# A change to a kernel

A Trainium2 kernel in raw Bass. Each change is traced through the code before it is run; then its result is given, and at the end why.

## The inputs

From the reference program:

~~~python
D_MODEL = 1024
BATCH = 1
SEQ = 512
DEPTH = 2
GRID_W = 64
N_MIXERS = 2
NA_HEADS = 16
NA_HEAD_DIM = D_MODEL // NA_HEADS
NA_KH = 8
NA_KW = 16
DA_HEADS = 8
DA_HEAD_DIM = D_MODEL // (2 * DA_HEADS)
Q_BLOCK = 128
T5_BUCKETS = 32
T5_MAX_DIST = 128
D_FF = 2816
CONV_WIDTH = 3
PLE_DIM = 256
N_NORMS = 5
N_A_LAYERS = (DEPTH + 1) // 2
N_B_LAYERS = DEPTH // 2
EPS = 1e-6
DEPTH_2 = 1
CHUNK = 64
HEAD_DIM = 64
N_MIX_HEADS = D_MODEL // HEAD_DIM
MLA_HEADS = N_MIX_HEADS // 4
RWKV_HEADS = (N_MIX_HEADS - MLA_HEADS) // 2
GDN_HEADS = N_MIX_HEADS - MLA_HEADS - RWKV_HEADS
RWKV_WIDTH = RWKV_HEADS * HEAD_DIM
MLA_WIDTH = MLA_HEADS * HEAD_DIM
GDN_WIDTH = GDN_HEADS * HEAD_DIM
MIX_WIDTH = RWKV_WIDTH + MLA_WIDTH + GDN_WIDTH
RWKV_DECAY_LORA = 64
RWKV_ICLR_LORA = 64
RWKV_GATE_LORA = 128
RWKV_GN_EPS = 64e-5
MLA_NOPE_DIM = 64
MLA_ROPE_DIM = 32
MLA_QK_DIM = MLA_NOPE_DIM + MLA_ROPE_DIM
MLA_V_DIM = HEAD_DIM
MLA_Q_LORA = 256
MLA_KV_LORA = 128
ROPE_BASE = 10000.0
def setup_inputs(seed=0):
    out = dict(first_inputs(seed))
    for name, value in second_inputs(seed + 1).items():
        if name != "x":
            out[name + "_2"] = value
    return out
def setup_inputs(seed=0):
    import zlib
    import numpy as np
    out = dict(_drawn_inputs(seed))
    spreads = {}
    factors = {'t5_table': 3.665,
     'ffn_conv_b': 3.503,
     'rwkv_w2_2': 8.0,
     'rwkv_a0_2': 8.0,
     'rwkv_k_k_2': 2.976,
     'rwkv_k_a_2': 2.774,
     'rwkv_gn_g_2': 8.0,
     'rwkv_gn_b_2': 53.357,
     'mla_q_norm_g_2': 8.0,
     'mla_w_uq_2': 2.777,
     'mla_kv_norm_g_2': 8.0,
     'mla_q_qk_g_2': 8.0,
     'mla_k_qk_g_2': 8.0,
     'gdn_o_norm_g_2': 7.171,
     'ln_ffn_g_2': 4.636,
     'rwkv_r_k_2': 2.807}
    for name, (base, spread) in spreads.items():
        noise = np.random.default_rng([zlib.crc32(name.encode()), seed]).standard_normal(out[name].shape)
        drawn = base * np.exp(spread * noise) if base else spread * noise
        out[name] = jnp.asarray(drawn.astype(out[name].dtype))
    for name, factor in factors.items():
        out[name] = (out[name] * factor).astype(out[name].dtype)
    return out
~~~

## The kernel

This version passes the check below. Parts that the changes do not touch are left out, as marked.

~~~python
import math
from collections import namedtuple
from contextlib import ExitStack
import numpy as np
import concourse.bass as bass
from concourse import mybir
F32 = mybir.dt.float32
F32R = mybir.dt.float32r
I32 = mybir.dt.int32
ALU = mybir.AluOpType
ACT = mybir.ActivationFunctionType
AX = mybir.AxisListType
LN_EXP = "natural_log_exp_and_others"
P = 128
S = 512
TT = S // P
# ... lines 17 to 33 left out
CHUNK = 64
NCH = S // CHUNK
MIX_T = 3
MLA_HEADS, MLA_QK, MLA_NOPE, MLA_ROPE = 4, 96, 64, 32
# ... lines 38 to 71 left out
def constants():
# ... lines 73 to 85 left out
    for lv in range(6):
# ... lines 87 to 98 left out
    pair = np.zeros((P, 3, P), np.float32)
# ... lines 100 to 107 left out
def mla_constants():
# ... lines 109 to 118 left out
    half = MLA_ROPE // 2
# ... lines 120 to 129 left out
class Program:
    def __init__(self, nc, ctx, dram):
        self.nc, self.dram = nc, dram
        self.sb = lambda name, shape, dt=F32: ctx.enter_context(nc.sbuf_tensor(name, shape, dt))
# ... lines 134 to 136 left out
        self.H = self.sb("H", [P, DT, S])
# ... lines 138 to 148 left out
    def c(self, name, rows=slice(0, P)):
        at, n = CONSTS[name]
        return self.const[rows, at:at + n]
    def p(self, name, j=0, rows=slice(0, P)):
        return self.par[rows, PARAMS[name] + j:PARAMS[name] + j + 1]
    def refill(self, sp, n, after=0):
# ... lines 155 to 167 left out
class Stage:
# ... lines 169 to 186 left out
    def ps(self, name, shape):
# ... lines 188 to 573 left out
def neighborhood(k, st, sp_, banks, sb, rhs, out):
# ... lines 575 to 587 left out
    t_ps = banks[:, 5:7, :].rearrange("p h (n q) -> p (h n) q", q=P)
# ... lines 589 to 596 left out
    def slot(t, h):
        return 2 * (t % 2) + h
    def half(h):
        return slice(64 * h, 64 * h + 64)
# ... lines 601 to 728 left out
    def vector(dve):
# ... lines 730 to 779 left out
        for j in range(DT):
            dve.wait_ge(sp_.rhs_rounded, j + 1)
            dve.scalar_tensor_tensor(out=sp_.lo(rhs[j]), in0=k.X[:, j, :], scalar=k.p("g00", j), in1=sp_.hi(rhs[j]).bitcast(F32),
                                     op0=ALU.mult, op1=ALU.subtract).then_inc(sp_.rhs_split, 1)
# ... lines 784 to 819 left out
    def scalar(act):
        def round_ahead(tile):
            sp_.round_chunk(act, 0, AT[tile] + SLOTS)
        def exponentials(t):
            for h in range(2):
                act.wait_ge(maxed, 2 * t + h + 1)
                for b in range(NB):
                    act.activation(e[:, slot(t, h), b, :], e[:, slot(t, h), b, :], ACT.Exp, bias=nmax[:, slot(t, h), b:b + 1],
                                   accum_out=tot[:, slot(t, h), b:b + 1]).then_inc(exped, 1)
        def weights_out(t, h):
# ... lines 830 to 832 left out
            act.activation(et[:, h, :, :], t_ps[:, :, :], ACT.Copy).then_inc(t_free, 1)
        def values_out(t):
# ... lines 835 to 837 left out
            act.activation(vt[:, :, :], t_ps[:, :, :], ACT.Copy).then_inc(t_free, 1)
# ... lines 839 to 889 left out
def differential(k, st, sp_, banks, sb, rhs, out, at, rhs_at):
# ... lines 891 to 908 left out
    heads = sb("heads", [P, 2, S])
# ... lines 910 to 914 left out
    t_ps = banks[:, 5, :].rearrange("p (t s) -> p t s", s=P)
# ... lines 916 to 935 left out
    def half(m):
        return slice(64 * m, 64 * m + 64)
# ... lines 938 to 1059 left out
    def vector(dve):
# ... lines 1061 to 1076 left out
        def split_qk(c):
            kind, h = ORDER[c]
            if kind < 2:
                dve.wait_ge(qk_rounded, ROUNDED.index(c) + 1)
                dve.tensor_tensor(lo[kind][:, h % 2, :], (qb, kb)[kind][:, h % 2, :], hi[:, 2 * kind + h % 2, :].bitcast(F32), ALU.subtract).then_inc(qk_split, 1)
# ... lines 1082 to 1110 left out
        def heads_lo(h):
            dve.wait_ge(out_rounded, h + 1)
            dve.tensor_tensor(sp_.lo(out[h]), heads[:, h % 2, :], sp_.hi(out[h]).bitcast(F32), ALU.subtract).then_inc(out_split, 1)
# ... lines 1114 to 1148 left out
    def scalar(act):
# ... lines 1150 to 1158 left out
        def weights_out(n):
# ... lines 1160 to 1162 left out
            act.activation(wt[:, n % LAG_O, :, :], t_ps, ACT.Copy).then_inc(t_free, 1)
        def values_out(h):
# ... lines 1165 to 1167 left out
            act.activation(vt[:, :, :], t_ps, ACT.Copy).then_inc(t_free, 1)
# ... lines 1169 to 1176 left out
        def head_out(h):
# ... lines 1178 to 1181 left out
            act.activation(heads[:, h % 2, :], o_ps, ACT.Copy).then_inc(o_out, 1)
            act.wait_ge(o_out, h + 1)
            act.activation(sq[:, h % 2, :], heads[:, h % 2, :], ACT.Square).then_inc(squared, 1)
        def round_head(h):
            act.wait_ge(normed, h + 1)
            act.activation(sp_.hi(out[h]), heads[:, h % 2, :], ACT.Copy).then_inc(out_rounded, 1)
# ... lines 1188 to 1232 left out
    def lo_x(dve, j):
        dve.wait_ge(sp_.rhs_rounded, rhs_at + j + 1)
        dve.scalar_tensor_tensor(out=sp_.lo(rhs[j]), in0=k.X[:, j, :], scalar=k.p("g10", j), in1=sp_.hi(rhs[j]).bitcast(F32),
                                 op0=ALU.mult, op1=ALU.subtract).then_inc(sp_.rhs_split, 1)
# ... lines 1237 to 1242 left out
def layer_tail(k, st, sp_, banks, pt, sb, layer, wo_slot, one, two, att, nxt):
# ... lines 1244 to 1281 left out
    def slot(norm, j):
# ... lines 1283 to 1290 left out
    def tensor(pe):
        def weights(c):
            pe.wait_ge(k.chunk_split, g0 + c + 1)
        def wo(pe, j, first, end):
# ... lines 1295 to 1298 left out
            for b in range(first, end):
                mm = sp_.multiply(pe, banks[:, j % 4, :], WO + j, b, wo_slot[b], b == 0, b == DT - 1)
                if j == DT - 1 and b == 3:
                    for pair in range(3):
                        pe.wait_ge(s["wo_gathered"], pair + 1)
# ... lines 1304 to 1375 left out
        for pair in range(2):
            pe.wait_ge(s["out_gathered"], pair + 1)
# ... lines 1378 to 1382 left out
        for pair in range(2, 4):
            pe.wait_ge(s["out_gathered"], pair + 1)
# ... lines 1385 to 1407 left out
    def scalar(act):
# ... lines 1409 to 1422 left out
        def normed(norm, j):
            act.wait_ge(s["added"], DT * norm + j + 1)
            act.activation(sp_.hi(slot(norm, j)), k.X[:, j, :], ACT.Copy, scale=k.p(gains[norm][1], j)).then_inc(sp_.rhs_rounded, 1)
# ... lines 1426 to 1488 left out
    def vector(dve):
        def split_embedding(at, n):
            for b in range(PLE_T):
                dve.wait_ge(s["pt_rounded"], n + b + 1)
                dve.tensor_tensor(sp_.lo(at[b]), pt[:, b, :], sp_.hi(at[b]).bitcast(F32),
                                  ALU.subtract).then_inc(s["pt_split"], 1)
        def lo(norm, j):
            dve.wait_ge(sp_.rhs_rounded, RHS + (DT if norm == 0 else 2 * DT + FT) + j + 1)
            dve.scalar_tensor_tensor(out=sp_.lo(slot(norm, j)), in0=k.X[:, j, :], scalar=k.p(gains[norm][1], j),
                                     in1=sp_.hi(slot(norm, j)).bitcast(F32), op0=ALU.mult,
                                     op1=ALU.subtract).then_inc(sp_.rhs_split, 1)
# ... lines 1500 to 1545 left out
        def gather(pair):
            dve.wait_ge(s["out_squared"], 2 * pair + 2)
            dve.tensor_tensor(k.H[:, 2 * pair, :], k.H[:, 2 * pair, :], k.H[:, 2 * pair + 1, :], ALU.add).then_inc(s["out_gathered"], 1)
# ... lines 1549 to 1586 left out
def layers(k):
    with Stage(k, "l") as st:
# ... lines 1589 to 1597 left out
        def under(prefix, ctx):
            return lambda name, shape, dt=F32: ctx.enter_context(k.nc.sbuf_tensor(f"{prefix}_{name}", shape, dt))
# ... lines 1600 to 1641 left out
def mixer_inputs(k, pi, kr, bi, ki, pc, rows2, cols):
    order = in2_order()
    shifted = [c for c in range(IN_T) if order[c] not in (MISC, G_GATE, G_GATE + 1, G_GATE + 2, M_Q, M_Q + 1, M_KV)]
    with Stage(k, "in2") as st:
# ... lines 1646 to 1673 left out
        with k.nc.Block() as block:
# ... lines 1675 to 1678 left out
            def _(pe):
# ... lines 1680 to 1687 left out
                def key_sums(i):
                    pe.wait_ge(s["kk_squared"], i + 1)
                    pe.wait_ge(s["ln_done"], i) if i else pe.wait_ge(s["gates"], 2 * MIX_T)
                    pe.matmul(bank_a, k.c("heads"), sq, start=True, stop=True).then_inc(s["ss_done"], 1)
                def bonus_sums(i):
# ... lines 1693 to 1695 left out
                    pe.matmul(bank_c, k.c("heads"), pi[:, R_K + i, :], start=True, stop=True).then_inc(s["bs_done"], 1)
# ... lines 1697 to 1702 left out
                def delta_sums(n):
# ... lines 1704 to 1708 left out
                    pe.matmul(side[:, n % 2, :], k.c("heads"), sqs[n % 3], start=True, stop=True).then_inc(s["g_ss_done"], 1)
# ... lines 1710 to 1846 left out
            def _(dve):
# ... lines 1848 to 1873 left out
                def decays(i):
# ... lines 1875 to 1880 left out
                    dve.tensor_tensor(ld, cw, ld, ALU.subtract).then_inc(s["cum"], 1)
# ... lines 1882 to 1905 left out
                def decay_sums():
# ... lines 1907 to 1914 left out
                    dve.tensor_tensor(gl.rearrange("p (c l) -> p c l", l=CHUNK),
                                      g3[:, :, CHUNK - 1:CHUNK].broadcast_to([6, NCH, CHUNK]), g3, ALU.subtract).then_inc(s["gl_done"], 1)
# ... lines 1917 to 1950 left out
                dve.wait_ge(s["bank_free"], IN_T)
        k.g += IN_T
def chunk_operators(k, pi, bi, kr, ki, mt, n0, pc, el, rows, cols):
    U8 = 2 * TT
    LV = 5
    HALF = TT * CHUNK
# ... lines 1957 to 1963 stand in the diff
        wu = st.sb("wu", [P, U8, P])
        di = st.sb("di", [P, NCH, CHUNK])
        akr = st.sb("akr", [P, 2, U8, 2, CHUNK])
        v_tok = st.sb("v_tok", [P, 2, TT, P])
        b_tok = st.sb("b_tok", [P, TT, P])
        ki_tok = st.sb("ki_tok", [P, TT, P])
# ... lines 1970 to 1980 stand in the diff
        DIAG = ((0, 0), (1, 1)), ((0, 1), (1, 0))
        def delta(i):
            return i >= MIX_T
        def bank(i, n):
            if i == 0 and n < 6:
                n = (n + 4) % 6
# ... lines 1987 to 1994 left out
            return el[:, i - MIX_T, :] if delta(i) else pc[:, i, :]
        def b_of(i):
            return v_tok[:, i % 2, :, :] if delta(i) else b_tok[:, :, :]
        def tiles(x):
            return x.rearrange("p (t s) -> p t s", s=P)
        def units(bk):
# ... lines 2001 to 2006 stand in the diff
            return mask.unsqueeze(1).broadcast_to([P, n, CHUNK])
        def level(lv):
            return k.c("levels")[:, lv * CHUNK:(lv + 1) * CHUNK]
        def chunk_of(t, c):
            return slice(t * P + c * CHUNK, t * P + c * CHUNK + CHUNK)
        with k.nc.Block() as block:
            @block.tensor
            def _(pe):
                def turn(src, bk, done):
                    for t in range(TT):
                        mm = pe.transpose(units(bk)[:, t, :], src(t), k.c("ident"))
                    mm.then_inc(s[done], 1)
                def by_keys(lhs, rhs, banks, cols):
                    for t in range(TT):
                        for pair in DIAG:
                            for h, c in pair:
                                mm = pe.matmul(ps[half(c), banks[h], t * cols:(t + 1) * cols], lhs(h, t, c), rhs(h, t, c), start=True, stop=True)
                    return mm
                def setup_rows(i):
# ... lines 2026 to 2028 left out
                    elif i == MIX_T + 1:
                        pe.wait_ge(s["ar_out"], 2 * MIX_T + 2)
                    else:
                        pe.wait_ge(s["a_out"], 2 * i)
                    pe.matmul(ps[:, bank(i, 0), :], bb, rows[1][64:70, :], start=True, stop=True).then_inc(s["bb_done"], 1)
                    if i < MIX_T + 2:
                        pe.wait_ge(s["key_out"], (3, 5)[i - MIX_T])
                    else:
                        pe.wait_ge(s["ar_out"], 2 * i - 1)
                    pe.matmul(ps[:, bank(i, 1), :], bb, rows[2][64:70, :], start=True, stop=True).then_inc(s["bb_done"], 1)
                def setup_tokens(i):
                    if delta(i):
# ... lines 2041 to 2043 left out
                        else:
                            pe.wait_ge(s["ar_out"], 2 * i)
# ... lines 2046 to 2055 left out
                    else:
                        if i == 0:
                            pe.wait_ge(s["a_out"], 2)
# ... lines 2059 to 2063 left out
                        if i == 0:
                            pe.wait_ge(s["ar_out"], 1)
# ... lines 2066 to 2068 left out
                def setup_a(i):
# ... lines 2070 to 2080 left out
                    by_keys(lambda h, t, c: kr[half(h), i % MIX_T, t, 0, c * CHUNK:(c + 1) * CHUNK],
                            lambda h, t, c: keys(i)[half(h), chunk_of(t, c)], (bank(i, n), bank(i, n + 1)), CHUNK).then_inc(s["a_ps"], 1)
                def setup_ar(i):
# ... lines 2084 to 2089 left out
                    pe.wait_ge(s["a_out"], 2 * i + 1)
                    by_keys(lambda h, t, c: keys(i)[half(h), chunk_of(t, c)],
                            lambda h, t, c: kr[half(h), i % MIX_T, t, :, c * CHUNK:(c + 1) * CHUNK], (bank(i, n), bank(i, n + 1)), P).then_inc(s["ar_ps"], 1)
                def setup_akr(i):
                    if i:
                        pe.wait_ge(s["a_out"], 2 * i + 2)
                        pe.wait_ge(s["ar_out"], 2 * i + 1)
                    else:
                        pe.wait_ge(s["ar_out"], 2)
                        pe.wait_ge(s["tok_out"], 1)
                    by_keys(lambda h, t, c: ki[half(h), i, chunk_of(t, c)],
                            lambda h, t, c: kr[half(h), i, t, :, c * CHUNK:(c + 1) * CHUNK], (bank(i, 6), bank(i, 7)), P).then_inc(s["akr_ps"], 1)
                def setup_x1(i):
                    pe.wait_ge(s["ar_out"], 2 * i + 2)
# ... lines 2104 to 2106 left out
                    for u in range(U8):
                        h, t = divmod(u, TT)
                        for c in range(2):
                            mm = pe.matmul(compact(bank(i, 8))[half(c), u, :], akr[half(c), i % 2, u, 0, :], v_tok[half(c), i % 2, t, half(h)],
                                           start=True, stop=True)
                    mm.then_inc(s["x1_ps"], 1)
                def setup_keys(i):
# ... lines 2114 to 2116 left out
                    else:
                        pe.wait_ge(s["a_out"], 2 * (i + 1) + 2)
                    turn(lambda t: keys(i)[:, t * P:t * P + P], key_bank(i, 0), "keys_turned")
                    pe.wait_ge(s["scaled"], 2 * i + 2)
                    if i == 2:
                        pe.wait_ge(s["ar_out"], 2 * (i + 1) + 1)
                    turn(lambda t: ki[:, i, t * P:t * P + P], key_bank(i, 1), "keys_turned")
                def finish_wu(i):
                    pe.wait_ge(s["u_out"], LV * (i + 1))
                    if not delta(i):
                        pe.wait_ge(s["x1_out"], i + 1)
                    if i:
                        pe.wait_ge(s["yn_out"], 2 * i)
                    for t in range(TT):
# ... lines 2131 to 2137 stand in the diff
                    for t in range(TT):
                        for pair in DIAG:
                            for c, h in pair:
                                pe.matmul(ps[half(h), F0 + c, t * CHUNK:(t + 1) * CHUNK], wu[half(c), TT * h + t, 0:64], ar[half(c), i % 2, TT * h + t, 1, :],
                                          start=True, stop=True)
                    if not delta(i):
                        pe.wait_ge(s["key_out"], 2 * i + 1)
                    for t in range(TT):
                        for pair in DIAG:
                            for c, h in pair:
                                mm = pe.matmul(ps[half(h), F0 + c, HALF + t * 64:HALF + (t + 1) * 64], wu[half(c), TT * h + t, 0:64],
                                               b_of(i)[half(c), t, half(h)], start=True, stop=True)
                    mm.then_inc(s["qm_ps"], 1)
                def finish_yn(i):
# ... lines 2152 to 2155 left out
                    for t in range(TT):
                        for pair in DIAG:
                            if not delta(i):
                                for c, h in pair:
                                    pe.matmul(ps[half(h), F0 + c, t * CHUNK:(t + 1) * CHUNK], v_tok[half(c), i % 2, t, half(h)], akr[half(c), i % 2, TT * h + t, 1, :],
                                              start=True, stop=False)
                            for c, h in pair:
                                pe.matmul(ps[half(h), F0 + c, t * CHUNK:(t + 1) * CHUNK], wu[half(c), TT * h + t, 64:128], ar[half(c), i % 2, TT * h + t, 1, :],
                                          start=delta(i), stop=True)
                    for t in range(TT):
                        for pair in DIAG:
                            if not delta(i):
                                for c, h in pair:
                                    pe.matmul(ps[half(h), F0 + c, HALF + t * 64:HALF + (t + 1) * 64], ki_tok[half(c), t, half(h)], v_tok[half(c), i % 2, t, half(h)],
                                              start=True, stop=False)
                            for c, h in pair:
# ... lines 2172 to 2177 stand in the diff
                    if lv:
                        pe.wait_ge(s["u_out"], n)
                    else:
# ... lines 2181 to 2212 stand in the diff
                        setup_akr(0)
                    invert_p(i, 0)
                    if i:
                        finish_qm(i - 1)
                    else:
                        setup_x1(0)
# ... lines 2219 to 2240 stand in the diff
                    if not delta(i):
                        setup_keys(i)
                finish_wu(PAIRS - 1)
                finish_qm(PAIRS - 1)
                finish_yn(PAIRS - 1)
            @block.scalar
            def _(act):
# ... lines 2248 to 2250 left out
                def tokens(i):
# ... lines 2252 to 2256 left out
                    if i >= 2:
                        act.wait_ge(s["wu_ps"], i - 1)
                    act.wait_ge(s["turned"], 2 * i + 1)
                    act.activation(kx[:, i % 2, :, 0:64].rearrange("p (h t) d -> p t h d", h=2),
                                   units(bank(i, 0)).rearrange("p t (h d) -> p t h d", h=2), ACT.Copy).then_inc(s["tok_out"], 1)
# ... lines 2262 to 2264 left out
                    act.activation(v_tok[:, i % 2, :, :], units(bank(i, 1)), ACT.Copy).then_inc(s["tok_out"], 1)
                def x1(i):
                    act.wait_ge(s["x1_ps"], i + 1)
                    act.activation(kx[:, i % 2, :, 64:128], compact(bank(i, 8)), ACT.Copy).then_inc(s["x1_out"], 1)
                def keys_out(i):
# ... lines 2270 to 2272 left out
                    act.activation(b_of(i), units(key_bank(i, 0)), ACT.Copy).then_inc(s["key_out"], 1)
                    act.wait_ge(s["keys_turned"], 2 * i + 2)
                    act.activation(ki_tok[:, :, :], units(key_bank(i, 1)), ACT.Copy).then_inc(s["key_out"], 1)
                def wu_out(i):
                    act.wait_ge(s["wu_ps"], i + 1)
                    if i:
                        act.wait_ge(s["yn_ps"], i)
                    both = ps[:, F0:F1 + 1, :].rearrange("p h (t d) -> p (h t) d", d=P)
                    if delta(i):
                        act.activation(wu[:, :, 64:128], both[:, :, 64:128], ACT.Copy).then_inc(s["wu_out"], 1)
                        act.activation(wu[:, :, 0:64], both[:, :, 0:64], ACT.Copy, scale=-1.0).then_inc(s["wu_out"], 1)
                    else:
                        act.activation(wu[:, 0:TT, :], both[:, 0:TT, :], ACT.Copy, scale=-1.0).then_inc(s["wu_out"], 1)
                        act.activation(wu[:, TT:U8, :], both[:, TT:U8, :], ACT.Copy, scale=-1.0).then_inc(s["wu_out"], 1)
                def yn_out(i):
                    act.wait_ge(s["yn_ps"], i + 1)
                    two = ps[:, F0:F1 + 1, :]
                    act.activation(values(i).rearrange("p (t c l) -> p c t l", c=2, l=CHUNK),
                                   two[:, :, 0:HALF].rearrange("p c (t l) -> p c t l", l=CHUNK), ACT.Copy).then_inc(s["yn_out"], 1)
                    act.activation(n0[:, i, :, :].rearrange("p (t c) d -> p c t d", c=2),
                                   two[:, :, HALF:S].rearrange("p c (t d) -> p c t d", d=64), ACT.Copy).then_inc(s["yn_out"], 1)
                def xt_out(i, lv):
                    n = LV * i + lv
# ... lines 2296 to 2303 stand in the diff
                    nxt = i + 1 < PAIRS
                    xt_out(i, 0)
                    if i:
                        wu_out(i - 1)
                    else:
                        x1(0)
                    if nxt and delta(i + 1):
                        queries(i + 1)
                    xt_out(i, 1)
# ... lines 2313 to 2316 left out
                    xt_out(i, 2)
                    xt_out(i, 3)
                    xt_out(i, 4)
# ... lines 2320 to 2323 left out
                wu_out(PAIRS - 1)
                yn_out(PAIRS - 1)
            @block.gpsimd
            def _(pool):
                def diagonal(i):
# ... lines 2329 to 2332 left out
                    pool.tensor_tensor(di[:, :, :], k.c("ident2").unsqueeze(1).broadcast_to([P, NCH, CHUNK]),
                                       end(i).unsqueeze(2).broadcast_to([P, NCH, CHUNK]), ALU.mult).then_inc(s["di_done"], 1)
                def decay_masks(i):
                    pool.wait_ge(s["exped"], 2 * (i - MIX_T) + 2)
                    pool.tensor_tensor(dec[:, :, :], dec[:, :, :], over(k.c("strict_low")), ALU.mult).then_inc(s["dmask"], 1)
                    pool.tensor_tensor(dect[:, :, :], dect[:, :, :], over(k.c("incl_up")), ALU.mult).then_inc(s["dmask"], 1)
# ... lines 2339 to 2345 left out
                def mask(i, lv):
                    n = LV * i + lv
                    if n:
                        pool.wait_ge(s["xt_ps"], n)
                    if lv == 0:
                        pool.wait_ge(s["a_out"], 2 * i + 2)
                    pool.tensor_tensor(M, A[i % 2], over(level(lv + 1)), ALU.mult).then_inc(s["masked"], 1)
# ... lines 2353 to 2370 left out
            def _(dve):
# ... lines 2372 to 2374 left out
                def delta_rows(i):
                    n = i - MIX_T
                    dve.wait_ge(s["bb_done"], 2 * n + 1)
                    dve.tensor_tensor(kr[:, n, :, 0, :], tiles(keys(i)), tiles(ps[:, bank(i, 0), :]), ALU.mult).then_inc(s["kb_out"], 1)
                    dve.wait_ge(s["bb_done"], 2 * n + 2)
                    dve.wait_ge(s["keys_turned"], 2 * n + 2)
                    dve.tensor_tensor(ki[:, n, :], pi[:, G_Q + n, :], ps[:, bank(i, 1), :], ALU.mult).then_inc(s["rows_out"], 1)
                    dve.tensor_copy(end(i), ps[:, bank(i, 1), CHUNK - 1:S:CHUNK]).then_inc(s["rows_out"], 1)
                def tokens(i):
# ... lines 2384 to 2387 left out
                    if n:
                        dve.wait_ge(s["a_out"], 2 * i)
                    dve.tensor_tensor(dec.rearrange("p (h t) l -> p h t l", h=2), row, spread(i, 0), ALU.subtract).then_inc(s["dif_done"], 1)
                    dve.wait_ge(s["dif_done"], n + 1)
                    if n:
                        dve.wait_ge(s["ar_out"], 2 * i)
# ... lines 2394 to 2396 left out
                    dve.wait_ge(s["wu_ps"], i - 1)
# ... lines 2398 to 2401 left out
                    dve.tensor_tensor(b_of(i).rearrange("p t (h d) -> p h t d", h=2), units(bank(i, 4)).rearrange("p t (h d) -> p h t d", h=2),
                                      spread(i, 3), ALU.mult).then_inc(s["cols_out"], 1)
                def a_out(i):
# ... lines 2405 to 2408 left out
                    if i >= 2:
                        dve.wait_ge(s["masked"], LV * (i - 1))
                    for h in range(2):
                        c = slice(TT * h, TT * h + TT)
                        dve.tensor_tensor(A[i % 2][:, c, :], ps[:, bank(i, n + h), 0:HALF].rearrange("p (t m) -> p t m", m=CHUNK),
                                          dec[:, c, :] if delta(i) else over(k.c("strict_low"), TT), ALU.mult).then_inc(s["a_out"], 1)
                def with_mask(i, src, dst, mask, done):
                    for h in range(2):
                        dve.tensor_tensor(dst[:, i % 2, TT * h:TT * h + TT, :, :], units(src[h]).rearrange("p t (k l) -> p t k l", k=2),
                                          mask.rearrange("p (k l) -> p k l", k=2).unsqueeze(1).broadcast_to([P, TT, 2, CHUNK]),
                                          ALU.mult).then_inc(s[done], 1)
                def ar_out(i):
# ... lines 2421 to 2423 left out
                    if delta(i):
                        dve.wait_ge(s["dmask"], 2 * (i - MIX_T) + 2)
                        for h in range(2):
                            c = slice(TT * h, TT * h + TT)
                            dve.tensor_tensor(ar[:, i % 2, c, :, :], units(bank(i, 7 + h)).rearrange("p t (k l) -> p t k l", k=2),
                                              dect[:, c, :].unsqueeze(2).broadcast_to([P, TT, 2, CHUNK]), ALU.mult).then_inc(s["ar_out"], 1)
                    else:
                        with_mask(i, (bank(i, 4), bank(i, 5)), ar, k.c("up0"), "ar_out")
                def akr_out(i):
                    dve.wait_ge(s["akr_ps"], i + 1)
                    if i >= 2:
# ... lines 2435 to 2463 stand in the diff
                        dve.wait_ge(s["scaled"], 2 * i + 2)
                        dve.wait_ge(s["keys_turned"], 2 * i + 1)
                    two = ps[:, F0:F1 + 1, :]
                    if delta(i):
                        dve.wait_ge(s["rows_out"], 2 * (i - MIX_T) + 1)
                        queries = ki[:, i - MIX_T, :].rearrange("p (t c l) -> p t c l", c=2, l=CHUNK)
                    else:
                        queries = kr[:, i, :, 1, :].rearrange("p t (c l) -> p t c l", c=2)
                    dve.tensor_tensor(keys(i).rearrange("p (t c l) -> p t c l", c=2, l=CHUNK),
                                      two[:, :, 0:HALF].rearrange("p c (t l) -> p t c l", l=CHUNK), queries, ALU.add).then_inc(s["q_out"], 1)
                    dve.wait_ge(s["di_done"], i + 1)
                    dve.tensor_tensor(mt[:, i, :, :].rearrange("p (t c) d -> p t c d", c=2),
                                      two[:, :, HALF:S].rearrange("p c (t d) -> p t c d", d=64),
                                      di[:, :, :].rearrange("p (t c) d -> p t c d", c=2), ALU.add).then_inc(s["mt_out"], 1)
                a_out(0)
                ar_out(0)
# ... lines 2480 to 2503 stand in the diff
                qm_out(PAIRS - 1)
                dve.wait_ge(s["mt_out"], PAIRS)
class Latent:
    def __init__(self, pi, bi, ki, kr, ms):
        flat = kr[:, :, :, :, :].rearrange("p a b c d -> p (a b c d)")
        self.uq = flat[:, 0:768].rearrange("p (b m) -> p b m", b=2)
# ... lines 2510 to 2521 left out
    def c(self, name, rows=slice(0, P)):
        at, n = MLA_CONSTS[name]
        return self.mc[rows, at:at + n]
def recurrence(k, mt, n0, qt, y0, pi, la):
# ... lines 2526 to 2528 left out
    with Stage(k, "rec") as st:
        state = st.sb("state", [P, NCH, NP, CHUNK])
        s_ps = st.ps("s_ps", [P, 2, S])
        y_ps = st.ps("y_ps", [P, 2, S])
        ready, stepped, y_done, added = (st.sem(n) for n in ("ready", "stepped", "y_done", "added"))
        loaded, weights_loaded, squared, scaled, silued, gq_done, trig, chain, sin_done, summed = (st.sem(n) for n in (
            "loaded", "weights_loaded", "squared", "scaled", "silued", "gq_done", "trig", "chain", "sin_done", "summed"))
# ... lines 2536 to 2639 left out
def mixer_tail(k, pi, y, la):
    with Stage(k, "mt") as st:
# ... lines 2642 to 2661 left out
        s_ps, t_ps, o_ps = a[:, 0:2, :], a[:, 2:4, :], ms[:, 1:3, :]
# ... lines 2663 to 2669 left out
        with k.nc.Block() as block:
# ... lines 2671 to 2674 left out
            def _(pe):
                def var(w):
# ... lines 2677 to 2679 left out
                    pe.matmul(sc(w), k.c("heads"), sq[order[w]], start=True, stop=True).then_inc(s["var_done"], 1)
                def up(u):
                    pe.wait_ge(s["a_out"], u - 2)
# ... lines 2683 to 2688 left out
                def key_rope(u):
                    pe.wait_ge(s["a_out"], u - 2)
                    pe.matmul(va(u), la.c("rep" if u == 8 else "rot_rep", r32), misc, start=True, stop=True).then_inc(s["a_ps"], 1)
                def query_rope():
                    pe.wait_ge(s["a_out"], 8)
# ... lines 2694 to 2713 left out
                def out_a(m, part):
                    if part == 0:
                        if m >= 2:
                            pe.wait_ge(s["added"], m - 1)
                        else:
                            pe.wait_ge(s["a_out"], 11)
# ... lines 2720 to 2780 left out
                for n in range(MIX_T):
                    if n == 2:
                        pe.wait_ge(s["lat_ln"], 1)
                    pe.matmul(va(n), k.c("heads"), y[n], start=True, stop=True).then_inc(s["a_ps"], 1)
# ... lines 2785 to 2829 left out
            def _(act):
                def ln(w):
# ... lines 2832 to 2838 left out
                    if w == 6:
                        act.wait_ge(s["a_out"], 6)
                    elif w == 9:
                        act.wait_ge(s["a_out"], 8)
# ... lines 2843 to 2847 left out
                def head_square(n):
                    src = (q + key[0:2] + [misc])[n]
                    dst = nsq[n] if n < 5 else nsq[5][r32, :]
                    if n < 5:
                        act.wait_ge(s["a_out"], 3 + n + 1)
# ... lines 2853 to 2899 left out
                for w in range(3, 6):
                    act.wait_ge(s["a_out"], w - 2)
# ... lines 2902 to 2946 left out
            def _(dve):
                link = linker(dve, s["inverted"])
                def evacuate(u):
                    dve.wait_ge(s["a_ps"], u + 1)
                    dst = (q + key)[u - 3]
                    dve.tensor_tensor(dst, va(u), la.rs_q if u < 6 else la.rs_kv, ALU.mult).then_inc(s["a_out"], 1)
# ... lines 2953 to 2976 left out
                def strongest(n):
# ... lines 2978 to 2980 left out
                    dve.tensor_tensor(own, own, k.c("mla_mask").unsqueeze(1).broadcast_to([P, 2, P]), ALU.add).then_inc(s["masked"], 1)
                    dve.wait_ge(s["masked"], n + 1)
# ... lines 2983 to 2998 left out
                for n in range(MIX_T):
                    dve.wait_ge(s["a_ps"], n + 1)
                    dve.scalar_tensor_tensor(out=y[n], in0=va(n), scalar=-1.0 / 64, in1=y[n], op0=ALU.mult, op1=ALU.add).then_inc(s["a_out"], 1)
# ... lines 3002 to 3014 left out
                dve.scalar_tensor_tensor(out=t2[:, 0, :], in0=va(8), scalar=k.p("k_qk", 1), in1=cs, op0=ALU.mult, op1=ALU.mult).then_inc(s["a_out"], 1)
                dve.wait_ge(s["a_ps"], 10)
                dve.tensor_tensor(t2[:, 1, :], va(9), sn, ALU.mult).then_inc(s["a_out"], 1)
                dve.wait_ge(s["a_out"], 10)
# ... lines 3019 to 3024 left out
                dve.tensor_tensor(t2[:, 1, :], va(10), sn, ALU.mult).then_inc(s["a_out"], 1)
                dve.wait_ge(s["a_out"], 11)
# ... lines 3027 to 3041 left out
                for n in range(2 * TT):
# ... lines 3043 to 3052 left out
                    if n == TT + 1:
                        dve.wait_ge(sp_.rhs_rounded, 7)
                        dve.tensor_tensor(sp_.r_lo[:, 3, :], o_ps[:, 0, :], sp_.r_hi[:, 3, :].bitcast(F32), ALU.subtract).then_inc(sp_.rhs_split, 1)
                dve.wait_ge(sp_.rhs_rounded, 8)
                dve.tensor_tensor(sp_.r_lo[:, 4, :], o_ps[:, 1, :], sp_.r_hi[:, 4, :].bitcast(F32), ALU.subtract).then_inc(sp_.rhs_split, 1)
# ... lines 3058 to 3123 left out
def lay_out(i):
# ... lines 3125 to 3185 left out
    half = T5_BUCKETS // 2
# ... lines 3187 to 3214 left out
~~~

## The check

Each version is built for the chip and then run in the instruction-level simulator with its race detector on. The run must end, and the outputs must be finite and agree with the reference within bounds. A version can fail by a data race, a semaphore race, a deadlock, NaN or inf, wrong values, a read of memory that it has not written, or a refusal by the build. The simulator fills memory that was never written with NaN and refuses most reads of bytes that still belong to an earlier tile.

## Change 1, to the kernel above

~~~diff
--- before.py
+++ after.py
@@ -1957,7 +1957,8 @@
     PAIRS = 2 * MIX_T
     with Stage(k, "ops") as st:
         slot = [k.H[:, j, :].rearrange("p (u m) -> p u m", m=CHUNK) for j in range(8)]
-        A, T, U = slot[0:2], slot[2:4], slot[4:6]
+        A, T = slot[0:2], slot[2:4]
+        U = [k.H[:, j, :].rearrange("p (t h m) -> p h t m", h=2, m=CHUNK) for j in (4, 5)]
         XT, M = slot[6], slot[7]
         ar = st.sb("ar", [P, 2, U8, 2, CHUNK])
         kx = st.sb("kx", [P, 2, U8, P])
@@ -1970,11 +1971,11 @@
         decays = akr[:, 1, :, :, :].rearrange("p u k l -> p (u k) l")
         dec, dect = decays[:, 0:U8, :], decays[:, U8:2 * U8, :]
         ps = st.ps("ps", [P, 8, S])
-        XT_B, P_B, PT_B = 0, 1, 2
+        TURN_B = 2
         SETUP = (3, 4, 7)
         F0, F1 = 5, 6
         names = ("turned", "tok_out", "keys_turned", "key_out", "a_ps", "a_out", "ar_ps", "ar_out", "akr_ps", "akr_out", "x1_ps", "x1_out", "masked",
-                 "t_init", "u_init", "chain", "xt_ps", "xt_out", "p_ps", "t_out", "pt_ps", "u_out", "wu_ps", "wu_out", "qm_ps",
+                 "u_init", "chain", "xt_ps", "xt_out", "t_ps", "t_out", "pt_ps", "u_out", "wu_ps", "wu_out", "qm_ps",
                  "q_out", "mt_out", "yn_ps", "yn_out", "row_ps", "dif_done", "clamped", "exped", "dmask", "scaled", "di_done",
                  "bb_done", "kb_out", "rows_out", "queries_out", "cols_out")
         s = {n: st.sem(n) for n in names}
@@ -2001,6 +2002,16 @@
             return ps[:, bk, :].rearrange("p (t s) -> p t s", s=P)
         def compact(bk):
             return ps[:, bk, :].rearrange("p (u m) -> p u m", m=CHUNK)
+        def xt_ps(c, t):
+            return ps[:, c, t * CHUNK:(t + 1) * CHUNK]
+        def pt_ps(h, t):
+            return ps[:, h, HALF + t * CHUNK:HALF + (t + 1) * CHUNK]
+        def all_xt():
+            return ps[:, 0:2, 0:HALF]
+        def all_pt():
+            return ps[:, 0:2, HALF:S].rearrange("p h (t m) -> p h t m", m=CHUNK)
+        def heads(x):
+            return x.rearrange("p (h t) m -> p h t m", h=2)
         def half(h):
             return slice(64 * h, 64 * h + 64)
         def over(mask, n=U8):
@@ -2131,7 +2142,7 @@
                         for h in range(2):
                             u = TT * h + t
                             for c in range(2):
-                                mm = pe.matmul(units(F0 + h)[half(c), t, :], U[i % 2][half(c), u, :], kx[half(c), i % 2, u, :], start=True, stop=True)
+                                mm = pe.matmul(units(F0 + h)[half(c), t, :], U[i % 2][half(c), h, t, :], kx[half(c), i % 2, u, :], start=True, stop=True)
                     mm.then_inc(s["wu_ps"], 1)
                 def finish_qm(i):
                     pe.wait_ge(s["wu_out"], 2 * i + 2)
@@ -2172,6 +2183,17 @@
                                 mm = pe.matmul(ps[half(h), F0 + c, HALF + t * 64:HALF + (t + 1) * 64], b_of(i)[half(c), t, half(h)], wu[half(c), TT * h + t, 64:128],
                                                start=delta(i), stop=True)
                     mm.then_inc(s["yn_ps"], 1)
+                def turn_u(i, lv):
+                    n = LV * i + lv
+                    if lv:
+                        pe.wait_ge(s["u_out"], n)
+                    else:
+                        pe.wait_ge(s["u_init"], i + 1)
+                    if n:
+                        pe.wait_ge(s["t_out"], n)
+                    for t in range(TT):
+                        mm = pe.transpose(units(TURN_B)[:, t, :], U[i % 2][:, :, t, :].rearrange("p h m -> p (h m)"), k.c("ident"))
+                    mm.then_inc(s["t_ps"], 1)
                 def invert_x(i, lv):
                     n = LV * i + lv
                     pe.wait_ge(s["masked"], n + 1)
@@ -2181,32 +2203,27 @@
                         pe.wait_ge(s["u_init"], i + 1)
                         if i:
                             pe.wait_ge(s["xt_out"], n)
-                    for u in range(U8):
-                        for c in range(2):
-                            mm = pe.matmul(compact(XT_B)[half(c), u, :], M[half(c), u, :], U[i % 2][half(c), u, :], start=True, stop=True)
+                    for t in range(TT):
+                        for pair in DIAG:
+                            for c, h in pair:
+                                mm = pe.matmul(xt_ps(c, t)[half(h)], M[half(c), TT * h + t, :], U[i % 2][half(c), h, t, :], start=True, stop=True)
                     mm.then_inc(s["xt_ps"], 1)
                 def invert_p(i, lv):
                     n = LV * i + lv
                     pe.wait_ge(s["xt_out"], n + 1)
-                    if lv:
-                        pe.wait_ge(s["t_out"], 4 * i + lv)
-                    else:
-                        pe.wait_ge(s["t_init"], i + 1)
-                    for u in range(U8):
-                        for c in range(2):
-                            mm = pe.matmul(compact(PT_B)[half(c), u, :], T[i % 2][half(c), u, :], XT[half(c), u, :], start=True, stop=True)
+                    pe.wait_ge(s["t_out"], n + 1)
+                    for t in range(TT):
+                        for pair in DIAG:
+                            for c, h in pair:
+                                mm = pe.matmul(pt_ps(h, t)[half(c)], T[i % 2][half(h), 2 * t + c, :], XT[half(h), TT * c + t, :], start=True, stop=True)
                     mm.then_inc(s["pt_ps"], 1)
-                    if lv < LV - 1:
-                        for u in range(U8):
-                            for c in range(2):
-                                mm = pe.matmul(compact(P_B)[half(c), u, :], XT[half(c), u, :], T[i % 2][half(c), u, :], start=True, stop=True)
-                        mm.then_inc(s["p_ps"], 1)
                 setup_a(0)
                 setup_ar(0)
                 setup_tokens(0)
                 for i in range(PAIRS):
                     nxt = i + 1 < PAIRS
                     invert_x(i, 0)
+                    turn_u(i, 0)
                     if i:
                         finish_wu(i - 1)
                     else:
@@ -2219,22 +2236,26 @@
                     if nxt and delta(i + 1):
                         setup_rows(i + 1)
                     invert_x(i, 1)
+                    turn_u(i, 1)
                     if i:
                         finish_yn(i - 1)
                     invert_p(i, 1)
                     if nxt:
                         setup_tokens(i + 1)
                     invert_x(i, 2)
+                    turn_u(i, 2)
                     if nxt:
                         setup_a(i + 1)
                     invert_p(i, 2)
                     if nxt:
                         setup_ar(i + 1)
                     invert_x(i, 3)
+                    turn_u(i, 3)
                     if nxt and not delta(i + 1):
                         setup_akr(i + 1)
                     invert_p(i, 3)
                     invert_x(i, 4)
+                    turn_u(i, 4)
                     if nxt and not delta(i + 1):
                         setup_x1(i + 1)
                     invert_p(i, 4)
@@ -2296,8 +2317,7 @@
                     act.wait_ge(s["xt_ps"], n + 1)
                     if n:
                         act.wait_ge(s["pt_ps"], n)
-                        act.wait_ge(s["p_ps"], 4 * i + lv)
-                    act.activation(XT, compact(XT_B), ACT.Copy).then_inc(s["xt_out"], 1)
+                    act.activation(XT.rearrange("p (c t) m -> p c (t m)", c=2), all_xt(), ACT.Copy).then_inc(s["xt_out"], 1)
                 act.preload_act_table_set(LN_EXP)
                 tokens(0)
                 for i in range(PAIRS):
@@ -2435,29 +2455,26 @@
                         dve.wait_ge(s["yn_ps"], i - 1)
                     with_mask(i, (bank(i, 6), bank(i, 7)), akr, k.c("up1"), "akr_out")
                 def init(i):
-                    dve.wait_ge(s["a_out"], 2 * i + 2)
+                    dve.wait_ge(s["ar_out"], 2 * i + 2)
                     if i >= 2:
                         dve.wait_ge(s["wu_ps"], i - 1)
-                        dve.wait_ge(s["pt_ps"], LV * (i - 1))
-                    dve.tensor_tensor(T[i % 2], A[i % 2], over(level(0)), ALU.mult).then_inc(s["chain"], 1)
-                    dve.wait_ge(s["ar_out"], 2 * i + 2)
+                        dve.wait_ge(s["t_ps"], LV * (i - 1))
+                    u0, eye = heads(ar[:, i % 2, :, 0, :]), heads(over(k.c("ident2")))
                     if delta(i):
-                        dve.tensor_tensor(U[i % 2], ar[:, i % 2, :, 0, :], over(k.c("up0")[:, 0:CHUNK]), ALU.mult).then_inc(s["chain"], 1)
-                    chained = i + max(i - MIX_T, 0)
-                    dve.wait_ge(s["chain"], chained + 1)
-                    dve.tensor_tensor(T[i % 2], over(k.c("ident2")), T[i % 2], ALU.subtract).then_inc(s["t_init"], 1)
-                    if delta(i):
-                        dve.wait_ge(s["chain"], chained + 2)
-                    dve.tensor_tensor(U[i % 2], over(k.c("ident2")), U[i % 2] if delta(i) else ar[:, i % 2, :, 0, :], ALU.subtract).then_inc(s["u_init"], 1)
+                        dve.tensor_tensor(U[i % 2], u0, heads(over(k.c("up0")[:, 0:CHUNK])), ALU.mult).then_inc(s["chain"], 1)
+                        dve.wait_ge(s["chain"], i - MIX_T + 1)
+                    dve.tensor_tensor(U[i % 2], eye, U[i % 2] if delta(i) else u0, ALU.subtract).then_inc(s["u_init"], 1)
+                def turned_out(i, lv):
+                    n = LV * i + lv
+                    dve.wait_ge(s["t_ps"], n + 1)
+                    if n:
+                        dve.wait_ge(s["pt_ps"], n)
+                    dve.tensor_copy(T[i % 2], compact(TURN_B)).then_inc(s["t_out"], 1)
                 def update(i, lv):
                     n = LV * i + lv
                     dve.wait_ge(s["pt_ps"], n + 1)
                     dve.wait_ge(s["u_out"], n) if lv else dve.wait_ge(s["u_init"], i + 1)
-                    dve.tensor_tensor(U[i % 2], U[i % 2], compact(PT_B), ALU.subtract).then_inc(s["u_out"], 1)
-                    if lv < LV - 1:
-                        dve.wait_ge(s["p_ps"], 4 * i + lv + 1)
-                        dve.wait_ge(s["t_out"], 4 * i + lv) if lv else dve.wait_ge(s["t_init"], i + 1)
-                        dve.tensor_tensor(T[i % 2], T[i % 2], compact(P_B), ALU.subtract).then_inc(s["t_out"], 1)
+                    dve.tensor_tensor(U[i % 2], U[i % 2], all_pt(), ALU.subtract).then_inc(s["u_out"], 1)
                 def qm_out(i):
                     dve.wait_ge(s["qm_ps"], i + 1)
                     if not delta(i):
@@ -2480,24 +2497,29 @@
                 init(0)
                 for i in range(PAIRS):
                     nxt = i + 1 < PAIRS
+                    turned_out(i, 0)
                     if i == 0:
                         akr_out(0)
                     update(i, 0)
+                    turned_out(i, 1)
                     if i:
                         qm_out(i - 1)
                     if nxt and delta(i + 1):
                         delta_rows(i + 1)
                     update(i, 1)
+                    turned_out(i, 2)
                     if nxt and delta(i + 1):
                         tokens(i + 1)
                     if nxt:
                         a_out(i + 1)
                     update(i, 2)
+                    turned_out(i, 3)
                     if nxt:
                         ar_out(i + 1)
                         if not delta(i + 1):
                             akr_out(i + 1)
                     update(i, 3)
+                    turned_out(i, 4)
                     if nxt:
                         init(i + 1)
                     update(i, 4)
~~~

### Trace

1. The hunks, in order.
 - `U` becomes a `(t h m)` layout seen as `p h t m`, in H slots 4 and 5. `A`, `T`, `XT` and `M` keep their layout.
 - `XT_B, P_B, PT_B = 0, 1, 2` go and `TURN_B = 2` comes. Semaphores `t_init` and `p_ps` go and `t_ps` comes.
 - The views `xt_ps(c,t)` and `all_xt` cover banks 0 and 1, columns 0:256. `pt_ps(h,t)` and `all_pt` cover banks 0 and 1, columns 256:512. `heads` is new.
 - `finish_wu` indexes U as `h, t`.
 - `turn_u` is new on PE. `invert_x` and `invert_p` write the new places, and the P product is dropped.
 - The PE loop gets five `turn_u` calls per pair.
 - ACT `xt_out` drops its `p_ps` wait and reads `all_xt()`.
 - DVE `init` no longer builds T, `turned_out` is new, `update` loses its T half, and the loop gets five `turned_out` calls.

2. Does the new algebra match? U[:, h, t, :] starts at column 128t+64h, so `U[:, :, t, :]` flattened as `(h m)` is 128 contiguous columns. The transpose takes partition (c,l), column (h,m) to partition (h,m), column 128t+64c+l. `T[half(h), 2t+c, :]` is therefore U(h,t,c) transposed. Old `T.T @ XT` with T = U^T gives U·XT, and new `T.T @ XT` contracts over m to the same product. XT for (h,c,t) is written at bank c, partitions half(h), and copied to block 4c+t, where `XT[half(h), TT * c + t, :]` reads it. The product lands in bank h, partitions half(c), columns 256+64t, which `all_pt()` reads as h, t, m. The values agree.

3. Are row tiles kept apart? In `invert_x` the operands start at half(c) and the output bank is c. In `invert_p` the operands start at half(h) and the bank is h. Row tile r always writes bank r, for both products. The Trainium skill's PSUM page forbids different row tiles in one bank at once and permits column tiles, so this closes. All matmuls of these two products use `start=True, stop=True`, so the bank-wide clearing of written bits harms no accumulation in banks 0 and 1.

4. Are the operands legal? `heads(over(...))` only splits a zero-step dimension. DVE operands are partition plus three dimensions. PSUM writes come from PE in fp32, and the copies land in SBUF. U is fully written by `init` before `u_init`. T is fully written by `turned_out(0,0)` before `invert_p(0,0)`, which waits `t_out` >= 1. Nothing is read unwritten.

5. Are T and XT overwritten too early? `turned_out` for n waits `pt_ps` >= n, so the preceding `invert_p` has read T. `xt_out` waits `pt_ps` >= n likewise. `turn_u` waits `t_out` >= n before reusing bank 2. Middle trip n=12 (i=2, lv=2): `u_out` >= 12, `t_out` >= 12, then `t_ps` 13. These close.

6. Is U reused safely? `init(2)` waits `wu_ps` >= 1, meaning `finish_wu(0)` has read U[0], and `t_ps` >= 5, meaning `turn_u(0,4)` is done. `finish_wu(0)` itself waited `u_out` >= 5, so the last update is complete too. The chain count for delta pairs is 1, 2, 3 at i = 3, 4, 5, matching one increment each.

7. Does the new order deadlock? At i=0, DVE blocks in `turned_out(0,0)` on `t_ps` 1. PE reaches `turn_u(0,0)` after `invert_x(0,0)`, which needs `masked` 1 and `u_init` 1. `turned_out(i,1)` now precedes `qm_out(i-1)` and `delta_rows(i+1)`. PE's `turn_u(i,1)` follows `finish_qm(i-1)`, which shows a wait on `wu_out`, fed by ACT. `turned_out(i,3)` precedes `ar_out(i+1)`, and `setup_akr(i+1)`, which waits for that, stands after `turn_u(i,3)`. The orders in the left-out Pool loop and in part of `setup_tokens` cannot be checked. No cycle shows.

8. Banks 0 and 1 are now shared by XT and PT, where XT had bank 0 and PT bank 2. Which engines can touch them together? Within a pair: `invert_p` waits `xt_out` n+1, so ACT is done reading. For lv > 0 `invert_x` waits `u_out` n, so DVE's read of `all_pt()` is done. That closes inside a pair.

9. What holds at the pair boundary? `invert_x(i+1, 0)` takes the other branch: `masked` >= n+1, `u_init` >= i+2 (for pair i+1) and `xt_out` >= n. It has no `u_out` wait. DVE issues `turned_out(i,4)`, `init(i+1)`, `update(i,4)`, so `u_init` is incremented before `update(i,4)` begins.

10. Numbers for i=3, a delta pair, so no `setup_keys` lies between. PE issues `invert_p(3,4)`, bringing `pt_ps` to 20, then `invert_x(4,0)` with n=20. Its waits are `masked` >= 21, `u_init` >= 5, `xt_out` >= 20. The last was already met by `invert_p(3,4)`. `mask(4,0)` shows waits on `xt_ps` >= 20 and `a_out` >= 10, neither of which follows `update(3,4)`. DVE `update(3,4)` needs `pt_ps` >= 20 and `u_out` >= 19, then reads `ps[:, 0:2, 256:512]` on all partitions. PE writes `ps[:, 0:2, 0:256]` at the same time.

11. Could another wait hide an order? `u_init` 5 comes from the DVE instruction directly in front of `update(3,4)`. It releases PE just as DVE proceeds to the update. The first `u_out` wait after it on PE is in `finish_wu(3)`, `u_out` >= 20, which comes after `invert_x(4,0)` and `turn_u(4,0)`. So nothing orders the PE writes with the DVE read. The same happens at i=4 to 5. At i=0..2 `setup_keys` intervenes, with its visible waits on `a_out`, `scaled` and `ar_out`, and some waits left out.

12. Do disjoint columns save it? The bytes are disjoint, so values alone would survive a byte-wise view. The PSUM page says that a TensorE write and a VectorE read in one bank and quadrant at once raise `PSUM_COLLISION` even at disjoint columns. Here both cover banks 0 and 1 in all four quadrants. `xt_out(4,0)` on ACT can also read banks 0 and 1 while DVE reads them, since it waits only `xt_ps` 21 and `pt_ps` 20.

13. Weighing: algebra, layouts, row tiles and the visible waits hold. The fault met first is the unordered bank sharing at a pair boundary, certain in the dependency graph for i=3 to 4 and likely to overlap in time. The values would otherwise be right. The forecast is a data race of the PSUM bank kind; the remaining doubt is whether the detector counts disjoint columns of one bank.

Verdict before the run: it fails with a data race (chance of passing: 20 in 100).

### Result

The version failed with a data race.

~~~text
PsumBankConflict: PSUM bank conflict (core 0): DVE READ(ops_ps) and the earlier PE WRITE(ops_ps) both use PSUM bank 0, partitions 0-31, and nothing orders them: the earlier instruction is PE instruction #7116 and engine DVE is only synchronized with PE instructions through #7103.
Prior Instruction I-11000 :  PE Matmult out=[dt.float32@ops_ps_set+64:[[4096, 64], [1, 64]]] in=[dt.float32@H_set+2688:[[4096, 64], [1, 64]], dt.float32@H_set+3648:[[4096, 64], [1, 64]]] start_tensor_calc=True stop_tensor_calc=True tile_size=(64, 64) tile_position=(0, 0) 
Current Instruction I-13274 : DVE TensorTensor wait:S[ops_u_out]>=4 out=[dt.float32@H_set+2048:[[4096, 128], [64, 2], [128, 4], [1, 64]]] in=[dt.float32@H_set+2048:[[4096, 128], [64, 2], [128, 4], [1, 64]], dt.float32@ops_ps_set+256:[[4096, 128], [512, 2], [1, 256]]] op=AluOpType.subtract  update:S[ops_u_out]++1
~~~

## Trying a fix

Steps 8 to 11 found this fault. The DVE read waiting `ops_u_out` >= 4 is `update(0, 4)`; PE #7116, reading `U[1]` at 2688 and `M` at 3648, is `invert_x(1, 0)`. The repair supplies the missing `u_out` wait there, also covering the later pairs.

~~~diff
--- before.py
+++ after.py
@@ -2204,4 +2204,5 @@
                         if i:
                             pe.wait_ge(s["xt_out"], n)
+                            pe.wait_ge(s["u_out"], n)
                     for t in range(TT):
                         for pair in DIAG:
~~~

At n=5 the wait needs `u_out` 5, so `update(0, 4)` has read banks 0 and 1 before PE writes them; ACT's next read follows through `xt_ps`. No deadlock shows: that update needs `pt_ps` 5, already issued by PE, and stands behind `init(1)`, whose `u_init` PE awaited anyway. Counts match at every pair boundary. What remains is a second fault resting on left-out bank choices or waits, which seems unlikely. Chance of passing: 88 in 100.

The patched version passed the check.

The run confirms that the added `u_out` wait closes the conflict and brings no deadlock in the simulator; the patched version was not run on a chip. It cures the fault. It gives up the overlap of `invert_x(i+1, 0)`, and of `turn_u(i+1, 0)` behind it on PE, with `update(i, 4)`, and keeps the packed banks. The `xt_out` wait above it was already met before the patch, by the wait in `invert_p(i, 4)`, as step 10 says for i=3. The printed lines show no other place to mend.

## Why change 1 failed

The deciding rule stands in the message and on the Trainium skill's PSUM page: unordered accesses by two engines to one bank and quadrant conflict, even at disjoint columns. Before the change XT had bank 0 and PT bank 2, so the missing wait did no harm. A chip would be harmed when the accesses overlap: `PSUM_COLLISION` and wrong data in the read (not run).

The trace in hindsight. The forecast was right. Steps 9 to 12 decided it, and they hold. The trace proved the boundary from i=3 to 4. The message shows 0 to 1, the first one, which step 11 left open because some waits of `setup_keys` are left out. Of its printed waits there, `a_out` 4 (if i=0 takes that branch) is met by `a_out(1)`, before `update(0,4)`. What raises `scaled` is left out, and the message confirms that neither it nor the unseen waits give an order. Step 13's doubt is settled: the checker goes by bank and partitions, not by columns, here PE columns 64 to 127 against DVE columns 256 to 511 of bank 0 in partitions 0-31.

To carry over. When two PSUM products that had separate banks are packed into one, check at every loop boundary, the first-level branch included, that each PE write is ordered, by a wait of its own or through other waits, with every other engine's accesses to the same bank and quadrant, whatever the columns. The same holds between two other engines, two reads included.
